# A change to a kernel

A Trainium2 kernel in raw Bass. Each change is traced through the code before it is run; then its result is given, and at the end why.

## The inputs

From the reference program:

~~~python
D_MODEL = 1024
BATCH = 1
SEQ = 512
DEPTH = 1
PLE_DIM = 256
N_HEADS = 8
HEAD_DIM = 64
N_KV_HEADS = 2
HEADS_PER_GROUP = N_HEADS // N_KV_HEADS
L_CMP = 32
D_STRIDE = 16
CMP_HIDDEN = 256
L_SLC = 64
N_SEL = 16
WINDOW = 512
Q_BLOCK = 128
N_BUCKETS = 32
MAX_EXACT = N_BUCKETS // 2
MAX_DISTANCE = 128
D_CONV = D_MODEL // 2
CONV_WIDTH = 31
D_FF = 2816
FFN_CONV_WIDTH = 3
EPS = 1e-6
NEG = -1e30
FORCE = 1e4
N_CONV_IN = 2 * D_CONV
N_Q = N_HEADS * HEAD_DIM
N_KV = 6 * N_KV_HEADS * HEAD_DIM
N_NSA_GATE = 3 * N_HEADS
N_MERGE = 2 * D_MODEL
N_IN = N_CONV_IN + N_Q + N_KV + N_NSA_GATE + N_MERGE
_first_inputs = first_inputs
_narrow_inputs = first_inputs
DEPTH_2 = 2
N_MIXERS = 2
N_HYENA = (DEPTH_2 + 1) // 2
N_RWKV = DEPTH_2 // 2
RMS_EPS = 1e-6
HY_ORDER = 2
HY_N_PROJ = HY_ORDER + 1
HY_SHORT_CONV = 3
HY_EMB = 33
HY_BANDS = (HY_EMB - 1) // 2
HY_FILTER_WIDTH = 64
HY_DECAY_TARGET = 1e-2
HY_FAST_DECAY_PCT = 0.3
HY_SLOW_DECAY_PCT = 1.5
RW_HEAD = 64
RW_DECAY_LORA = 64
def setup_inputs(seed=0):
    out = dict(first_inputs(seed))
    for name, value in second_inputs(seed + 1).items():
        if name != "x":
            out[name + "_2"] = value
    for name, value in third_inputs(seed + 2).items():
        if name != "x":
            out[name + "_3"] = value
    return out
def setup_inputs(seed=0):
    import zlib
    import numpy as np
    out = dict(_drawn_inputs(seed))
    spreads = {}
    factors = {}
    for name, (base, spread) in spreads.items():
        noise = np.random.default_rng([zlib.crc32(name.encode()), seed]).standard_normal(out[name].shape)
        drawn = base * np.exp(spread * noise) if base else spread * noise
        out[name] = jnp.asarray(drawn.astype(out[name].dtype))
    for name, factor in factors.items():
        out[name] = (out[name] * factor).astype(out[name].dtype)
    return out
~~~

## The kernel

This version passes the check below. Parts that the changes do not touch are left out, as marked.

~~~python
from contextlib import ExitStack
import numpy as np
import concourse.bass as bass
from concourse import mybir
ALU = mybir.AluOpType
ACT = mybir.ActivationFunctionType
F32 = mybir.dt.float32
F32R = mybir.dt.float32r
U32 = mybir.dt.uint32
AX = mybir.AxisListType.X
P = 128
SEQ = 512
D = 1024
KT = D // P
JT = SEQ // P
SLOTS = 2
# ... lines 17 to 21 left out
EPS = 1e-6
# ... lines 23 to 25 left out
        self.eng, self.sem, self.base, self.n = eng, sem, 0, 0
    def start(self, base):
        self.base, self.n = base, 0
    def mark(self, ins):
        ins.then_inc(self.sem, 1)
        self.n += 1
        return self.n
    def settle(self, upto=None):
        self.eng.wait_ge(self.sem, self.base + (self.n if upto is None else upto))
# ... lines 35 to 50 left out
        self.nc, self.aps, self.layout, self.ctx = nc, aps, layout, ctx
        self.weights = aps["weights"]
        self.total = self.weights.shape[0]
        self.first = 0
        self.cleared = []
        sb = self.sb
        self.ring = sb("weight_ring", [P, SLOTS, CHUNK])
        self.cols = sb("columns_sb", list(aps["columns"].shape))
        self.const = sb("constants_sb", list(aps["constants"].shape))
        self.banks = ctx.enter_context(nc.psum_tensor("banks", [P, 8, 512], F32))
        self.landed = [ctx.enter_context(nc.semaphore(f"weights_landed_{s}")) for s in range(SLOTS)]
        self.x = sb("residual", [P, KT, SEQ])
        self.hT = sb("normed", [P, KT, SEQ])
    def sb(self, name, shape, dt=F32, ctx=None):
        return (ctx or self.ctx).enter_context(self.nc.sbuf_tensor(name, shape, dt))
    def col(self, name, i=0, n=1):
        at = self.layout["columns"][name][0]
        return self.cols[:, bass.ds(i + at, n)] if not isinstance(i, int) else self.cols[:, at + i:at + i + n]
    def con(self, name):
        at, n = self.layout["constants"][name]
        return self.const[:, at:at + n]
    def slot(self, p):
        return (self.first + p) % SLOTS
    def chunk(self, p, k):
        return self.ring[:, self.slot(p), :].rearrange("p (k n) -> p k n", k=k)
    def arrived(self, pe, p, i):
        pe.wait_ge(self.landed[self.slot(p)], 16 * (i + (self.first + p) // SLOTS + 1))
    def feed(self, sp, count, used, per=1, base=0):
        def load(p, i):
            n = self.first + p + 2 * i
            if isinstance(i, int) and n + SLOTS >= self.total:
                return
            sp.wait_ge(used, base + per * (p + 2 * i + 1))
            sp.dma_start(self.ring[:, self.slot(p), :], self.weights[n + SLOTS]).then_inc(self.landed[self.slot(p)], 16)
        if self.first + count + SLOTS > self.total:
            for c in range(count):
                load(c % 2, c // 2)
        else:
            pairs(sp, count, load)
class Shared:
    pass
def stage(G, name, ctx, *semaphores):
    S = {s: G.nc.alloc_semaphore(f"{name}_{s}") for s in semaphores}
    def retire():
        for sem in G.cleared:
            G.nc.release_semaphore(sem)
        G.cleared = list(S.values())
        for sem in G.cleared:
            G.nc.gpsimd.sem_clear(sem)
    ctx.callback(retire)
    return S
# ... lines 102 to 110 left out
        mm = pe.matmul(G.banks[:, bank, :], G.con("ones"), sq[:, k, :], start=(k == 0), stop=(k == KT - 1))
# ... lines 112 to 121 left out
RMS = ("squared", "summed", "mean_done", "root_done", "rstd_done", "h_ready")
def project(pe, G, p, m, bank, rhs, k_tiles=KT, first_wait=None):
# ... lines 124 to 127 left out
        mm = pe.matmul(G.banks[:, bank, :], w[:, k, m * P:(m + 1) * P], rhs[:, k, :],
                       start=(k == 0), stop=(k == k_tiles - 1))
# ... lines 130 to 139 left out
def feed_forward(G, name, gain, taps, act_func, shift=0, keep=1.0):
    nc = G.nc
    conv = taps is not None
    chunks = UP_CHUNKS + DOWN_CHUNKS
    up_halves, down_halves = 2 * UP_CHUNKS, FT // 2
    half = CHUNK // 2
    with ExitStack() as ctx:
        S = stage(G, name, ctx, *RMS, "h_high", "h_split", "rounded", "split", "gate_val", "gate_free", "value_free", "centre", "tap",
                  "activated", "hidden", "tile_high", "tile_split", "down_used", "down_done", "added")
        gT = G.sb(name + "_hidden", [P, FT, SEQ], ctx=ctx)
        sq = gT[:, 0:KT, :]
        rstd = G.sb(name + "_rstd", [P, SEQ], ctx=ctx)
        gc = G.sb(name + "_gate", [P, 2, SEQ], ctx=ctx)
        vc = G.sb(name + "_value", [P, 2, SEQ], ctx=ctx)
        w_parts = [G.sb(name + "_weights_" + part, [P, 2, half], F32R, ctx=ctx) for part in ("high", "low")]
        h_parts = [G.sb(name + "_in_" + part, [P, KT, SEQ], F32R, ctx=ctx) for part in ("high", "low")]
        of = G.x if gain is None else G.hT
# ... lines 157 to 172 left out
                pool.tensor_tensor(parts[1], landed, parts[0].bitcast(F32), ALU.subtract).then_inc(S["split"], 1)
            def chunk(p, i):
                for h in range(2):
                    low(p, i, h, True)
# ... lines 177 to 213 left out
        def _(act):
            def high(p, i, h, up):
                G.arrived(act, p, i)
                landed, parts = landed_half(p, h, up)
                act.activation(parts[0], landed, ACT.Copy).then_inc(S["rounded"], 1)
# ... lines 219 to 228 left out
            def chunk(p, i):
                for h in range(2):
                    t = 4 * i + 2 * p + h
                    b = 4 * p + 2 * h
                    act.wait_ge(S["gate_val"], 8 * i + 4 * p + 2 * h + 2)
                    high(1 - p, i + p, h, isinstance(i, int) is False or 2 * i + p + 1 < UP_CHUNKS)
                    act.wait_ge(S["hidden"], t + 1)
                    if conv:
                        act.activation(gc[:, h, :], G.banks[:, b, :], ACT.Identity, bias=G.col(taps, 8 * t + 3),
                                       scale=G.col(taps, 8 * t + 2 - shift)).then_inc(S["centre"], 1)
                        act.activation(vc[:, h, :], G.banks[:, b + 1, :], ACT.Identity, bias=G.col(taps, 8 * t + 7),
                                       scale=G.col(taps, 8 * t + 6 - shift)).then_inc(S["centre"], 1)
                        act.wait_ge(S["gate_free"], 4 + t + 1)
                        act.activation(gc[:, h, :], gc[:, h, :], act_func).then_inc(S["activated"], 1)
                    else:
                        act.activation(gc[:, h, :], G.banks[:, b, :], act_func).then_inc(S["activated"], 1)
# ... lines 245 to 257 left out
        def _(dve):
            dve.sem_inc(S["gate_free"], 4)
            dve.sem_inc(S["value_free"], 4)
            dve.sem_inc(S["hidden"], 2)
# ... lines 262 to 265 left out
                dve.tensor_tensor(h_parts[1][:, k, :], of[:, k, :], h_parts[0][:, k, :].bitcast(F32), ALU.subtract).then_inc(S["h_split"], 1)
# ... lines 267 to 271 left out
            def chunk(p, i):
                for h in range(2):
                    t = 4 * i + 2 * p + h
                    b = 4 * p + 2 * h
                    if conv:
                        dve.wait_ge(S["centre"], 2 * t + 2)
                        for s, (tap, to, of) in enumerate(sides):
                            for q, buf in enumerate((gc, vc)):
                                if s == 1:
                                    dve.wait_ge(S["tap"], 2 * t + q + 1)
                                ins = dve.scalar_tensor_tensor(
# ... lines 283 to 295 left out
                    dve.tensor_tensor(gT[:, t, :], gc[:, h, :], value, ALU.mult).then_inc(S["hidden"], 1)
# ... lines 297 to 309 left out
class Layout:
    def __init__(self):
        self.chunks, self.column_parts, self.columns, self.n_columns = [], [], {}, 0
        self.constant_parts, self.constants, self.n_constants = [], {}, 0
    def chunk(self, *parts):
        c = np.zeros((P, CHUNK), np.float32)
        at = 0
        for part in parts:
            c[:part.shape[0], at:at + part.shape[1]] = part
            at += part.shape[1]
        assert at <= CHUNK
        self.chunks.append(c)
# ... lines 322 to 324 left out
    def column_chunks(self, w, order=None):
        if order is not None:
            w = w[:, order]
        for c in range(0, w.shape[1], 512):
            self.chunk(self.matrix(w[:, c:c + 512]))
# ... lines 330 to 333 left out
        self.columns[name] = (self.n_columns, value.shape[1])
# ... lines 335 to 341 left out
        self.constants[name] = (self.n_constants, value.shape[1])
# ... lines 343 to 352 left out
HEADS, GROUPS, DH = 8, 2, 64
PER_GROUP = HEADS // GROUPS
L_CMP, D_STRIDE = 32, 16
N_CMP = (SEQ - L_CMP) // D_STRIDE + 1
TAPS = 31
CT = 4
BIAS_W = 896
BIAS_ROW = 1024
def lay_first(L, a):
    w_in = a["w_in"][0]
    tile = lambda at, t: at + t * P + np.arange(P)
    q0, kv0, ng0, mg0 = 1024, 1536, 2304, 2328
    for c in range(2):
        L.column_chunks(w_in, np.concatenate([tile(0, 2 * c), tile(512, 2 * c), tile(0, 2 * c + 1), tile(512, 2 * c + 1)]))
    d = np.arange(DH)
    L.column_chunks(w_in, np.concatenate([q0 + (g * PER_GROUP + t) * DH + d for t in range(PER_GROUP) for g in range(GROUPS)]))
# ... lines 369 to 377 stand in the diff
    L.column_chunks(a["w_out"][0])
    L.column_chunks(a["w_up"][0], L.up_order())
    L.row_chunks(a["w_down"][0])
    L.column_chunks(a["w_ple_gate"][0])
    L.chunk(L.matrix(a["w_ple"][0]))
    L.vector("norm_mix", a["norm_mix"][0])
    L.column("conv_w", a["conv_dw_w"][0].reshape(TAPS, CT, P).transpose(2, 1, 0).reshape(P, CT * TAPS))
# ... lines 385 to 396 left out
    b = np.where(m < 16, m, np.minimum(far, 31))
    b = np.where(n < 0, 32, b)
    return (np.arange(33)[:, None] == b[None]).astype(np.float32)
def front(G, T):
# ... lines 401 to 413 stand in the diff
        work = G.sb("front_work", [P, CT, SEQ], ctx=ctx)
        onehot = work[0:33, 0:2, :].rearrange("p a n -> p (a n)")
        rows = work[0:HEADS, 2:4, :].rearrange("p a n -> p (a n)")
        rstd = G.sb("front_rstd", [P, SEQ], ctx=ctx)
        sg = G.sb("front_glu_gate", [P, 2, SEQ], ctx=ctx)
        w2 = G.sb("cmp_w2", [P, 2, 2, DH], ctx=ctx)
        bias = G.sb("cmp_bias", [P, 2, 4], ctx=ctx)
        hid = G.sb("cmp_hidden", [P, 2, 2, GROUPS, N_CMP], ctx=ctx)
# ... lines 422 to 428 stand in the diff
        landed = lambda n: column_unit(G, chunk_of(n), n % 4)
        mg_bank = lambda f: 7 - 7 * (f % 2)
# ... lines 431 to 445 stand in the diff
            sp.wait_ge(S["stored"], 16 * COPIES)
            sp.wait_ge(S["summed"], 1)
            for h in range(HEADS):
                sp.dma_start(T.W[:, h, :], bass.AP(tensor=rows_dram, offset=h * COPIES * BIAS_ROW + P - 1,
# ... lines 450 to 487 stand in the diff
                        pe.wait_ge(ready, k + 1)
# ... lines 489 to 506 stand in the diff
                    mm = exact_product(pe, out, [x[:, k, j * P:(j + 1) * P] for x in T.h_parts],
# ... lines 508 to 559 stand in the diff
            arrived(pe, CONV_OUT)
            pe.wait_ge(S["silu_done"], CT)
            pe.wait_ge(S["kv_done"], 2)
            for m in range(KT):
                if m == 0:
                    pe.wait_ge(S["mg_done"], 8)
                project(pe, G, CONV_OUT, m, m, work, k_tiles=CT).then_inc(S["out_done"], 1)
        @block.scalar
        def _(act):
# ... lines 569 to 571 left out
                act.activation(x_squared[:, k, :], G.x[:, k, :], ACT.Square).then_inc(S["squared"], 1)
            def high(n):
                if n % 4 == 0:
                    arrived(act, chunk_of(n))
# ... lines 576 to 584 stand in the diff
                act.activation(T.h_parts[0][:, k, :], G.hT[:, k, :], ACT.Copy).then_inc(S["h_high"], 1)
# ... lines 586 to 593 stand in the diff
                    act.activation(sg[:, n // 2 % 2, :], G.banks[:, n, :], ACT.Sigmoid).then_inc(S["gate_done"], 1)
                elif 8 <= n < 12:
                    act.activation(T.qT[:, n - 8, :], G.banks[:, n % 8, :], ACT.Copy, scale=-DH ** -0.5).then_inc(S["evacuated"], 1)
                elif 12 <= n < 16:
                    m = n - 12
                    for odd in range(2):
                        of_rows = slice(64 * odd, 64 * odd + 64)
                        of = bass.AP(tensor=G.banks[of_rows, 4 + m, odd:odd + 1].tensor, offset=G.banks[of_rows, 4 + m, odd:odd + 1].offset,
                                     ap=[G.banks[of_rows, 4 + m, :].ap[0], [2, L_CMP // 2], [D_STRIDE, N_CMP]])
                        ins = act.activation(T.kcol[of_rows, m // 2, :, m % 2, 0:N_CMP], of, ACT.Copy)
# ... lines 604 to 623 stand in the diff
                   .then_inc(S["hidden_bias"], 1)
                act.wait_ge(S["hidden_bias"], s + 1)
                for m in range(2):
                    for g in range(GROUPS):
                        act.activation(hid[:, s, m, g, :], half[s][:, m, g, 0:N_CMP], ACT.Gelu_apprx_tanh,
# ... lines 629 to 651 stand in the diff
            for t in range(CT):
                act.wait_ge(S["scaled"], t + 1)
                act.activation(work[:, t, :], T.conv[:, t, :], ACT.Silu, bias=G.col("conv_ln_b", t), scale=G.col("conv_ln_g", t))\
                   .then_inc(S["silu_done"], 1)
            merge_gate(7)
# ... lines 657 to 663 stand in the diff
                dve.tensor_tensor(T.h_parts[1][:, k, :], G.hT[:, k, :], T.h_parts[0][:, k, :].bitcast(F32), ALU.subtract).then_inc(S["h_split"], 1)
            for s, name in enumerate(("pe_k", "pe_v")):
                for g in range(GROUPS):
                    dve.tensor_copy(T.kcol[:, s, :, g, N_CMP], G.col(name, 0, L_CMP // 2)).then_inc(S["padded"], 1)
            dve.wait_ge(S["padded"], 1)
            done = Link(dve, S["tap_done"])
# ... lines 670 to 701 stand in the diff
            for t in range(CT):
                dve.tensor_tensor(T.conv[:, t, :], T.conv[:, t, :], rstd[:, :], ALU.mult).then_inc(S["scaled"], 1)
            for m in range(KT):
                dve.wait_ge(S["out_done"], m + 1)
                dve.wait_ge(S["mg_done"], m + 1)
                dve.tensor_tensor(G.hT[:, m, :], G.banks[:, m, :], G.hT[:, m, :], ALU.mult).then_inc(S["mixed"], 1)
        G.first += 11
def attention(G, T):
    nc = G.nc
    CMP, SLC, WIN = range(3)
    units = [(j, b, g) for j in range(JT) for b in (SLC, WIN, CMP) for g in range(GROUPS)]
    U = len(units)
    width = lambda u: N_CMP if units[u][1] == CMP else P * (units[u][0] + 1)
    PER_HEAD = 2
    W_UNITS = PER_HEAD * PER_GROUP
    STEPS = U // PER_HEAD
    with ExitStack() as ctx:
        S = stage(G, "attn", ctx, "staged", "scored", "lowest", "expd", "turned", "copied", "weighed",
                  "inverted", "coefficient", "combined", "rounded", "split", "mg_sum", "mg_done")
        sc = G.sb("attn_scores", [P, 2, SEQ], ctx=ctx)
        pT = G.sb("attn_probs_T", [P, 2, SEQ], ctx=ctx)
        stat = G.sb("attn_stats", [P, 3, U], ctx=ctx)
        lowest, total, coef = (stat[:, n, :] for n in range(3))
        block = ctx.enter_context(nc.Block())
        SCORE, TURN, OUT, MG = 0, 2, 4, 6
        parts = lambda f: [w[:, f % 2, :].rearrange("p (k n) -> p k n", k=KT) for w in T.w_parts]
# ... lines 728 to 738 stand in the diff
            def scores(u, i):
                j, b, g = units[u]
                n = U * i + u
                rows = slice(g * DH, (g + 1) * DH)
# ... lines 743 to 756 left out
            def values(u, i):
# ... lines 758 to 763 left out
                cols = slice(g * DH, (g + 1) * DH)
                if b == CMP:
                    pe.matmul(out, pT[0:N_CMP, u % 2, 0:P], T.vc[0:N_CMP, cols], start=True, stop=True).then_inc(S["weighed"], 1)
                else:
                    for s in range(j + 1):
                        at = (b - 1) * P + g * DH
                        mm = pe.matmul(out, pT[:, u % 2, s * P:(s + 1) * P], T.vtok[:, s, at:at + DH],
# ... lines 771 to 807 stand in the diff
                s = sc[:, u % 2, 0:width(u)]
                act.activation(s, s, ACT.Exp, bias=lowest[:, u:u + 1], scale=-1.0, accum_out=total[:, u:u + 1]).then_inc(S["expd"], 1)
            def copy(u, i):
                n = U * i + u
# ... lines 812 to 814 left out
                j, b, g = units[u]
                rows, cols = (N_CMP, P) if b == CMP else (P, width(u))
                act.activation(pT[0:rows, u % 2, 0:cols], G.banks[0:rows, TURN + u % 2, 0:cols], ACT.Copy).then_inc(S["copied"], 1)
# ... lines 818 to 836 stand in the diff
            def bias(u, i):
                j, b, g = units[u]
                n = U * i + u
# ... lines 840 to 850 left out
            def combine(u, i):
# ... lines 852 to 864 left out
                else:
                    dve.wait_ge(S["combined"], n)
                    ins = dve.scalar_tensor_tensor(out=o, in0=out, scalar=coef[:, u:u + 1], in1=o, op0=ALU.mult, op1=ALU.add)
# ... lines 868 to 874 left out
def merge_branches(G, T):
    nc = G.nc
    with ExitStack() as ctx:
        S = stage(G, "mix", ctx, "turned", "copied", "opened", "attn_done", "gated", "mixed", "mixed_high", "mixed_split",
                  "rounded", "split", "out_done", "added")
# ... lines 880 to 882 left out
        parts = lambda n: [w[:, n % 2, :].rearrange("p (k n) -> p k n", k=KT) for w in T.w_parts]
        landed = lambda n: column_unit(G, 1 + n // 4, n % 4)
# ... lines 885 to 897 left out
                pool.tensor_copy(parts(n)[0], landed(n)).then_inc(S["rounded"], 1)
                pool.wait_ge(S["rounded"], n + 1)
                pool.tensor_tensor(parts(n)[1], landed(n), parts(n)[0].bitcast(F32), ALU.subtract).then_inc(S["split"], 1)
# ... lines 901 to 932 left out
        def _(dve):
            def split(m):
                dve.wait_ge(S["mixed_high"], m + 1)
                dve.tensor_tensor(T.h_parts[1][:, m, :], G.hT[:, m, :], T.h_parts[0][:, m, :].bitcast(F32), ALU.subtract)\
                   .then_inc(S["mixed_split"], 1)
# ... lines 938 to 955 left out
        S = stage(G, "ple", ctx, *RMS, "p_loaded", "gate_sum", "gate_done", "embedded", "gated", "added")
        pT = G.sb("ple_pT", [P, 2, SEQ], ctx=ctx)
        sg = G.sb("ple_gate", [P, KT, SEQ], ctx=ctx)
        rstd = G.sb("ple_rstd", [P, SEQ], ctx=ctx)
# ... lines 960 to 1000 left out
        S = stage(G, name, ctx, *RMS)
        sq = G.sb(name + "_squares", [P, KT, SEQ], ctx=ctx)
        rstd = G.sb(name + "_rstd", [P, SEQ], ctx=ctx)
# ... lines 1004 to 1016 left out
        T = Shared()
        T.spread = G.nc.alloc_semaphore("bias_spread")
        T.W = G.sb("bias_tiles", [P, HEADS, BIAS_W], ctx=ctx)
        T.qT = G.sb("qT", [P, PER_GROUP, SEQ], ctx=ctx)
        T.kcol = G.sb("compress_columns", [P, 2, L_CMP // 2, GROUPS, N_CMP + 1], ctx=ctx)
        T.ksw = G.sb("keys_T", [P, 2, SEQ], ctx=ctx)
        T.vtok = G.sb("values", [P, JT, 256], ctx=ctx)
        T.gates = G.sb("branch_gates", [P, JT, 3 * HEADS], ctx=ctx)
        T.kcT = G.sb("compressed_keys_T", [P, N_CMP], ctx=ctx)
        T.vc = G.sb("compressed_values", [P, GROUPS * DH], ctx=ctx)
        T.h_parts = [G.sb("first_in_" + part, [P, KT, SEQ], F32R, ctx=ctx) for part in ("high", "low")]
        T.w_parts = [G.sb("first_weights_" + part, [P, 2, UNIT], F32R, ctx=ctx) for part in ("high", "low")]
# ... lines 1029 to 1032 left out
        T.o = G.sb("attn_out", [P, JT, SEQ], ctx=ctx)
        T.mgB = G.sb("merge_gates", [P, KT, SEQ], ctx=ctx)
# ... lines 1035 to 1070 left out
    tables = [L.matrix(t) for t in dft_tables()]
# ... lines 1072 to 1105 left out
        S = stage(G, "filt", ctx, "decay_loaded", "layer_sum", "step", "sine_in", "sine_done", "filter_sum", "scaled", "added",
                  "spectra", "even_copied", "joined")
# ... lines 1108 to 1110 left out
        both = G.sb("filt_sum_difference", [P, 2, 2, JT, HALF_D], ctx=ctx)
# ... lines 1112 to 1213 left out
        S = stage(G, "hyin", ctx, *RMS, "edges", "tile_sum", "biased", "centre", "left", "right", "product", "h_high", "h_split", "rounded", "split")
        sq = T.uT
        z = G.sb("hyin_z", [P, 4, SEQ + 2], ctx=ctx)
        rstd, c = T.x0T[:, 0, :], T.x0T[:, 4:8, :]
# ... lines 1218 to 1232 left out
                pool.tensor_tensor(parts[1], landed, parts[0].bitcast(F32), ALU.subtract).then_inc(S["split"], 1)
# ... lines 1234 to 1236 left out
            def chunk(p, i):
                for m in range(4):
                    pe.wait_ge(S["biased"], 8 * i + 4 * p + m + 1)
                    pe.wait_ge(S["split"], 4 * i + 2 * p + m // 2 + 1)
                    w = landed_half(m // 2)[1]
                    for k in range(KT):
                        if p == m == 0:
                            pe.wait_ge(S["h_split"], k + 1)
                        mm = exact_product(pe, G.banks[:, 4 * p + m, :], [x[:, k, m % 2 * P:(m % 2 + 1) * P] for x in w],
                                           [x[:, k, :] for x in h_parts], start=(k == 0), stop=(k == KT - 1))
                    mm.then_inc(S["tile_sum"], 1)
# ... lines 1248 to 1251 left out
            def high(n):
                G.arrived(act, n // 2 % 2, n // 4)
                landed, parts = landed_half(n)
                act.activation(parts[0], landed, ACT.Copy).then_inc(S["rounded"], 1)
# ... lines 1256 to 1277 left out
                dve.tensor_tensor(h_parts[1][:, k, :], G.hT[:, k, :], h_parts[0][:, k, :].bitcast(F32), ALU.subtract).then_inc(S["h_split"], 1)
            def convolve(p, i, m, n, to):
                b = z[:, m, :]
                dve.wait_ge(S["biased"], 8 + n + 1)
                dve.tensor_scalar(to, b[:, 1:SEQ + 1], G.col("hy_conv", 5 * n + 1), G.col("hy_conv", 5 * n + 3),
                                  ALU.mult, ALU.add).then_inc(S["centre"], 1)
                dve.wait_ge(S["centre"], n + 1)
                dve.scalar_tensor_tensor(out=to, in0=b[:, 0:SEQ], scalar=G.col("hy_conv", 5 * n), in1=to,
                                         op0=ALU.mult, op1=ALU.add).then_inc(S["left"], 1)
                dve.wait_ge(S["left"], n + 1)
                dve.scalar_tensor_tensor(out=to, in0=b[:, 2:SEQ + 2], scalar=G.col("hy_conv", 5 * n + 2), in1=to,
                                         op0=ALU.mult, op1=ALU.add).then_inc(S["right"], 1)
# ... lines 1290 to 2293 left out
            def convolve(h, s):
                for m in range(4):
                    at = 6 * (4 * h + 16 * s + m)
                    dve.wait_ge(S["biased"], 8 * h + 4 * s + m + 1)
                    if s:
                        dve.wait_ge(S["silu_done"], 8 * h + m + 1)
                    for tap in range(M_TAPS):
                        of = z[:, m, tap:tap + SEQ]
                        if tap == 0:
                            step(dve.tensor_scalar(cv[:, m, :], of, G.col("m_conv", at), G.col("m_conv", at + 4), ALU.mult, ALU.add))
                            continue
                        ins = dve.scalar_tensor_tensor(out=cv[:, m, :], in0=of, scalar=G.col("m_conv", at + tap), in1=cv[:, m, :],
                                                       op0=ALU.mult, op1=ALU.add)
                        if tap < M_TAPS - 1:
                            step(ins)
                    ins.then_inc(S["conv_done"], 1)
# ... lines 2310 to 2786 left out
~~~

## The check

Each version is built for the chip and then run in the instruction-level simulator with its race detector on. The run must end, and the outputs must be finite and agree with the reference within bounds. A version can fail by a data race, a semaphore race, a deadlock, NaN or inf, wrong values, a read of memory that it has not written, or a refusal by the build. The simulator fills memory that was never written with NaN and refuses most reads of bytes that still belong to an earlier tile.

## Change 1, to the kernel above

~~~diff
--- before.py
+++ after.py
@@ -369,9 +369,10 @@
     L.column_chunks(w_in, np.concatenate([kv0 + (s * GROUPS + g) * DH + d for s in (0, 1) for g in range(GROUPS) for _ in range(2)]))
     L.column_chunks(w_in, np.concatenate([kv0 + s * P + np.arange(P) for s in (2, 4, 3, 5)]))
     L.chunk(L.matrix(np.ascontiguousarray(w_in[:, ng0:ng0 + 24])), L.matrix(a["w_ck2"][0]), L.matrix(a["w_cv2"][0]))
+    L.column_chunks(w_in[:, mg0:mg0 + 512])
     L.chunk(L.matrix(a["w_ck1"][0]))
     L.chunk(L.matrix(a["w_cv1"][0]))
-    L.column_chunks(w_in[:, mg0:mg0 + D])
+    L.column_chunks(w_in[:, mg0 + 512:mg0 + D])
     L.row_chunks(a["w_conv_out"][0])
     L.column_chunks(w_in[:, mg0 + D:mg0 + 2 * D])
     L.row_chunks(a["w_attn_out"][0])
@@ -401,13 +402,13 @@
     nc = G.nc
     COPIES = 16
     rows_dram = nc.dram_tensor("bias_rows", [HEADS, COPIES, BIAS_ROW], F32, kind="Internal")
-    PROJECTED, MERGE = 5, 2
-    GATES, HIDDEN, MG, CONV_OUT = 5, 6, 8, 10
-    UNITS = 4 * PROJECTED + 4 * MERGE
-    chunk_of = lambda n: n // 4 if n < 4 * PROJECTED else MG + n // 4 - PROJECTED
+    PROJECTED, MERGE = 20, 8
+    BY_POOL, BY_DVE = 6, 22
+    GATES, MG_0, HIDDEN, MG_1, CONV_OUT, MG_2 = 5, 6, 7, 9, 10, 11
+    chunk_of = lambda n: (0, 1, 2, 3, 4, MG_0, MG_1, MG_2)[n // 4]
     with ExitStack() as ctx:
-        S = stage(G, "front", ctx, *RMS, "x_0", "x_1", "x_2", "x_3", "tables", "onehot", "looked_up", "rows_done", "stored",
-                  "h_high", "h_split", "rounded", "split", "tile_done", "gate_done", "glu_done", "evacuated", "padded", "tap_done",
+        S = stage(G, "front", ctx, *RMS, "x_0", "x_1", "x_2", "x_3", "constants", "columns", "onehot", "looked_up", "rows_done", "stored",
+                  "h_high", "h_split", "rounded", "split_by_pool", "split_by_dve", "split_ahead", "tile_done", "gate_done", "glu_done", "evacuated", "padded", "tap_done",
                   "gates_sum", "gates_done", "w2_copied", "hidden_sum", "hidden_bias", "hidden_done", "kv_sum", "kv_done",
                   "mg_sum", "mg_done", "conv_sum", "conv_mean", "centred", "conv_squared", "squares_sum", "var_done", "conv_root",
                   "conv_rstd", "scaled", "silu_done", "out_done", "mixed")
@@ -422,7 +423,8 @@
         x_squared = T.W[:, :, :].rearrange("p h n -> p (h n)")[:, 0:KT * SEQ].rearrange("p (k n) -> p k n", k=KT)
         mean = sg[:, 0, :]
         block = ctx.enter_context(nc.Block())
-        half = [G.banks[:, 1 + s, 0:4 * 32].rearrange("p (m g c) -> p m g c", m=2, g=GROUPS) for s in range(2)]
+        GATE_BANK, HIDDEN_BANK, KEY_BANK, VALUE_BANK, MEAN_BANK, SQUARE_BANK = 4, 5, 2, 3, 4, 5
+        half = [G.banks[:, HIDDEN_BANK + s, 0:4 * 32].rearrange("p (m g c) -> p m g c", m=2, g=GROUPS) for s in range(2)]
         chunk = lambda c, k: G.chunk(c, k)
         arrived = lambda eng, c: G.arrived(eng, c % 2, c // 2)
         parts = lambda n: [w[:, n % 2, :].rearrange("p (k n) -> p k n", k=KT) for w in T.w_parts]
@@ -431,15 +433,15 @@
         @block.sync
         def _(sp):
             x = G.aps["x"].rearrange("(k p) n -> p k n", p=P)
+            sp.dma_start(G.const[:, :], G.aps["constants"]).then_inc(S["constants"], 16)
             sp.dma_start(G.x[:, 0:2, :], x[:, 0:2, :]).then_inc(S["x_0"], 16)
             sp.dma_start(G.x[:, 2:4, :], x[:, 2:4, :]).then_inc(S["x_1"], 16)
-            sp.dma_start(G.const[:, :], G.aps["constants"]).then_inc(S["tables"], 16)
             sp.dma_start(G.x[:, 4:6, :], x[:, 4:6, :]).then_inc(S["x_2"], 16)
             sp.dma_start(G.x[:, 6:8, :], x[:, 6:8, :]).then_inc(S["x_3"], 16)
-            sp.dma_start(G.cols[:, :], G.aps["columns"]).then_inc(S["tables"], 16)
+            sp.dma_start(G.cols[:, :], G.aps["columns"]).then_inc(S["columns"], 16)
+            sp.dma_start(G.ring[:, 0, :], G.weights[0]).then_inc(G.landed[0], 16)
             sp.dma_start(onehot, G.aps["buckets"]).then_inc(S["onehot"], 16)
-            for s in range(SLOTS):
-                sp.dma_start(G.ring[:, s, :], G.weights[s]).then_inc(G.landed[s], 16)
+            sp.dma_start(G.ring[:, 1, :], G.weights[1]).then_inc(G.landed[1], 16)
             sp.wait_ge(S["rows_done"], 2)
             for c in range(COPIES):
                 sp.dma_start(rows_dram.ap()[:, c, :], rows).then_inc(S["stored"], 16)
@@ -450,38 +452,43 @@
                                                    ap=[[BIAS_ROW - P // COPIES, COPIES], [-1, P // COPIES], [1, BIAS_W]]))\
                   .then_inc(T.spread, 16)
             first = G.first
-            for c in range(PROJECTED):
-                G.feed(sp, 1, S["split"], per=4, base=4 * c)
+            G.feed(sp, 1, S["split_by_pool"], base=3)
+            G.first += 1
+            for c in range(1, 5):
+                G.feed(sp, 1, S["split_by_dve"], base=4 * c - 3)
                 G.first += 1
             sp.wait_ge(S["w2_copied"], 2)
             G.feed(sp, 1, S["gates_sum"])
             G.first += 1
+            G.feed(sp, 1, S["split_by_dve"], base=PROJECTED + 3 - BY_POOL)
+            G.first += 1
             for s in range(2):
                 G.feed(sp, 1, S["hidden_sum"], base=s)
                 G.first += 1
-            for c in range(MERGE):
-                G.feed(sp, 1, S["split"], per=4, base=4 * (PROJECTED + c))
-                G.first += 1
+            G.feed(sp, 1, S["split_by_dve"], base=PROJECTED + 7 - BY_POOL)
+            G.first += 1
             G.feed(sp, 1, S["out_done"], per=KT)
             G.first = first
         @block.gpsimd
         def _(pool):
-            for n in range(UNITS):
+            for n in (*range(BY_POOL), *range(BY_POOL + BY_DVE, PROJECTED + MERGE + 2)):
                 pool.wait_ge(S["rounded"], n + 1)
-                pool.tensor_tensor(parts(n)[1], landed(n), parts(n)[0].bitcast(F32), ALU.subtract).then_inc(S["split"], 1)
+                pool.tensor_tensor(parts(n)[1], landed(n), parts(n)[0].bitcast(F32), ALU.subtract)\
+                    .then_inc(S["split_by_pool" if n < BY_POOL else "split_ahead"], 1)
         @block.tensor
         def _(pe):
-            pe.wait_ge(S["tables"], 32)
+            pe.wait_ge(S["constants"], 16)
             for k in range(KT):
                 pe.wait_ge(S["squared"], k + 1)
                 mm = pe.matmul(G.banks[:, 7, :], G.con("ones"), x_squared[:, k, :], start=(k == 0), stop=(k == KT - 1))
             mm.then_inc(S["summed"], 1)
-            pe.wait_ge(S["onehot"], 16)
-            for n in range(2):
-                pe.matmul(G.banks[0:HEADS, 5 + n, :], G.col("rel_bias", 0, HEADS)[0:33, :], onehot[:, n * 512:(n + 1) * 512],
-                          start=True, stop=True).then_inc(S["looked_up"], 1)
+            def split(n):
+                if n < BY_POOL:
+                    pe.wait_ge(S["split_by_pool"], n + 1)
+                else:
+                    pe.wait_ge(S["split_by_dve"], n + 1 - BY_POOL)
             def unit(n, bank, ready=None):
-                pe.wait_ge(S["split"], n + 1)
+                split(n)
                 w = parts(n)
                 for k in range(KT):
                     if ready is not None:
@@ -489,18 +496,36 @@
                     mm = exact_product(pe, G.banks[:, bank, :], [x[:, k, :] for x in w], [x[:, k, :] for x in T.h_parts],
                                        start=(k == 0), stop=(k == KT - 1))
                 return mm
-            for n in range(18):
+            for n in range(16):
                 if n == 5:
                     pe.wait_ge(S["rows_done"], 2)
                 if n == 8:
                     pe.wait_ge(S["glu_done"], 2)
                 if n == 12:
                     pe.wait_ge(S["glu_done"], 4)
-                if n == 16:
+                unit(n, n % 8, S["h_split"] if n == 0 else None).then_inc(S["tile_done"], 1)
+                if n == 0:
+                    pe.wait_ge(S["columns"], 16)
+                    pe.wait_ge(S["onehot"], 16)
+                    for c in range(2):
+                        pe.matmul(G.banks[0:HEADS, 5 + c, :], G.col("rel_bias", 0, HEADS)[0:33, :], onehot[:, c * 512:(c + 1) * 512],
+                                  start=True, stop=True).then_inc(S["looked_up"], 1)
+            arrived(pe, GATES)
+            w = G.ring[:, G.slot(GATES), 0:KT * 24].rearrange("p (k n) -> p k n", k=KT)
+            for m in range(2):
+                if m == 0:
                     pe.wait_ge(S["evacuated"], 2)
-                unit(n, n % 8, S["h_split"] if n == 0 else None).then_inc(S["tile_done"], 1)
-            pe.wait_ge(S["split"], 20)
-            pe.wait_ge(S["evacuated"], 4)
+                unit(16 + m, m).then_inc(S["tile_done"], 1)
+                if m == 0:
+                    pe.wait_ge(S["evacuated"], 5)
+                for j in range(2 * m, 2 * m + 2):
+                    for k in range(KT):
+                        mm = pe.matmul(G.banks[:, GATE_BANK, j * 24:(j + 1) * 24], G.hT[:, k, j * P:(j + 1) * P], w[:, k, :],
+                                       start=(k == 0), stop=(k == KT - 1))
+            mm.then_inc(S["gates_sum"], 1)
+            split(18)
+            split(19)
+            pe.wait_ge(S["evacuated"], 8)
             for j in range(JT):
                 out = G.banks[:, 2 + j // 2, (j % 2) * 256:(j % 2) * 256 + 256].rearrange("p (u n) -> p u n", u=2)
                 for k in range(KT):
@@ -508,52 +533,45 @@
                                        [x[:, :, k * P:(k + 1) * P] for x in T.w_parts], start=(k == 0), stop=(k == KT - 1))
                 if j % 2:
                     mm.then_inc(S["tile_done"], 1)
-            pe.wait_ge(S["evacuated"], 10)
-            arrived(pe, GATES)
-            w = G.ring[:, G.slot(GATES), 0:KT * 24].rearrange("p (k n) -> p k n", k=KT)
-            for j in range(JT):
-                for k in range(KT):
-                    mm = pe.matmul(G.banks[:, 0, j * 24:(j + 1) * 24], G.hT[:, k, j * P:(j + 1) * P], w[:, k, :],
-                                   start=(k == 0), stop=(k == KT - 1))
-            mm.then_inc(S["gates_sum"], 1)
-            for s in range(2):
-                arrived(pe, HIDDEN + s)
-                w = chunk(HIDDEN + s, 16)
-                for m in range(2):
-                    for l in range(16):
-                        mm = pe.matmul(G.banks[:, 1 + s, m * 64:(m + 1) * 64], w[:, l, m * P:(m + 1) * P],
-                                       T.kcol[:, s, l, :, :], start=(l == 0), stop=(l == 15))
-                    if m:
-                        mm.then_inc(S["hidden_sum"], 1)
             def merge_unit(f):
                 if f == 1:
-                    pe.wait_ge(S["gates_done"], 1)
+                    pe.wait_ge(S["evacuated"], 9)
                 if f >= 2:
                     pe.wait_ge(S["mg_done"], f - 1)
-                unit(4 * PROJECTED + f, mg_bank(f)).then_inc(S["mg_sum"], 1)
-            merge_unit(0)
-            merge_unit(1)
-            pe.wait_ge(S["hidden_done"], 8)
-            for g in range(GROUPS):
-                for m in range(2):
-                    pe.matmul(G.banks[g * DH:(g + 1) * DH, 3, 0:N_CMP], w2[:, 0, m, :], hid[:, 0, m, g, :],
-                              start=(m == 0), stop=(m == 1))
-                for m in range(2):
-                    mm = pe.matmul(G.banks[0:N_CMP, 4, g * DH:(g + 1) * DH], hid[:, 1, m, g, :], w2[:, 1, m, :],
-                                   start=(m == 0), stop=(m == 1))
-            mm.then_inc(S["kv_sum"], 1)
-            merge_unit(2)
-            merge_unit(3)
+                unit(PROJECTED + f, mg_bank(f)).then_inc(S["mg_sum"], 1)
+            def hidden(s, m):
+                if m == 0:
+                    arrived(pe, HIDDEN + s)
+                w = chunk(HIDDEN + s, 16)
+                for l in range(16):
+                    mm = pe.matmul(G.banks[:, HIDDEN_BANK + s, m * 64:(m + 1) * 64], w[:, l, m * P:(m + 1) * P],
+                                   T.kcol[:, s, l, :, :], start=(l == 0), stop=(l == 15))
+                if m:
+                    mm.then_inc(S["hidden_sum"], 1)
+            for f in range(4):
+                merge_unit(f)
+                hidden(f // 2, f % 2)
             pe.wait_ge(S["tap_done"], TAPS * CT)
+            pe.wait_ge(S["gates_done"], 1)
             for t in range(CT):
-                mm = pe.matmul(G.banks[:, 5, :], G.con("ones"), T.conv[:, t, :], start=(t == 0), stop=(t == CT - 1))
+                mm = pe.matmul(G.banks[:, MEAN_BANK, :], G.con("ones"), T.conv[:, t, :], start=(t == 0), stop=(t == CT - 1))
             mm.then_inc(S["conv_sum"], 1)
             merge_unit(4)
             merge_unit(5)
+            pe.wait_ge(S["hidden_done"], 8)
+            pe.wait_ge(S["evacuated"], 12)
+            for g in range(GROUPS):
+                for m in range(2):
+                    pe.matmul(G.banks[g * DH:(g + 1) * DH, KEY_BANK, 0:N_CMP], w2[:, 0, m, :], hid[:, 0, m, g, :],
+                              start=(m == 0), stop=(m == 1))
+                for m in range(2):
+                    mm = pe.matmul(G.banks[0:N_CMP, VALUE_BANK, g * DH:(g + 1) * DH], hid[:, 1, m, g, :], w2[:, 1, m, :],
+                                   start=(m == 0), stop=(m == 1))
+            mm.then_inc(S["kv_sum"], 1)
             pe.wait_ge(S["centred"], CT)
             for t in range(CT):
                 pe.wait_ge(S["conv_squared"], t + 1)
-                mm = pe.matmul(G.banks[:, 6, :], G.con("ones"), work[:, t, :], start=(t == 0), stop=(t == CT - 1))
+                mm = pe.matmul(G.banks[:, SQUARE_BANK, :], G.con("ones"), work[:, t, :], start=(t == 0), stop=(t == CT - 1))
             mm.then_inc(S["squares_sum"], 1)
             merge_unit(6)
             merge_unit(7)
@@ -576,9 +594,6 @@
                 act.activation(parts(n)[0], landed(n), ACT.Copy).then_inc(S["rounded"], 1)
             act.wait_ge(S["mean_done"], 1)
             act.activation(rstd[:, :], rstd[:, :], ACT.Sqrt).then_inc(S["root_done"], 1)
-            for n in range(2):
-                act.wait_ge(S["looked_up"], n + 1)
-                act.activation(rows[:, n * 512:(n + 1) * 512], G.banks[0:HEADS, 5 + n, :], ACT.Copy, scale=-1.0).then_inc(S["rows_done"], 1)
             high(0)
             for k in range(KT):
                 act.wait_ge(S["h_ready"], k + 1)
@@ -586,8 +601,12 @@
             high(1)
             for n in range(18):
                 act.wait_ge(S["tile_done"], n + 1)
-                if n + 2 < 4 * PROJECTED:
-                    high(n + 2)
+                high(n + 2)
+                if n == 0:
+                    for c in range(2):
+                        act.wait_ge(S["looked_up"], c + 1)
+                        act.activation(rows[:, c * 512:(c + 1) * 512], G.banks[0:HEADS, 5 + c, :], ACT.Copy, scale=-1.0)\
+                           .then_inc(S["rows_done"], 1)
                 if n < 8 and n % 2:
                     if n >= 4:
                         act.wait_ge(S["glu_done"], n // 2 - 1)
@@ -604,20 +623,21 @@
                     ins.then_inc(S["evacuated"], 1)
                 elif n >= 16:
                     act.activation(T.ksw[:, n - 16, :], G.banks[:, n % 8, :], ACT.Copy).then_inc(S["evacuated"], 1)
-            for m in range(2):
-                act.wait_ge(S["tile_done"], 18 + m + 1)
-                act.activation(T.vtok[:, 2 * m:2 * m + 2, :], G.banks[:, 2 + m, :].rearrange("p (j n) -> p j n", j=2),
-                               ACT.Copy).then_inc(S["evacuated"], 1)
             arrived(act, GATES)
             for s in range(2):
                 at = KT * 24 + s * 2 * DH
                 act.activation(w2[:, s, :, :], G.ring[:, G.slot(GATES), at:at + 2 * DH].rearrange("p (m n) -> p m n", m=2), ACT.Copy)\
                    .then_inc(S["w2_copied"], 1)
             act.wait_ge(S["gates_sum"], 1)
-            act.activation(T.gates[:, :, :], G.banks[:, 0, 0:JT * 24].rearrange("p (j n) -> p j n", j=JT), ACT.Sigmoid)\
+            act.activation(T.gates[:, :, :], G.banks[:, GATE_BANK, 0:JT * 24].rearrange("p (j n) -> p j n", j=JT), ACT.Sigmoid)\
                .then_inc(S["gates_done"], 1)
-            high(4 * PROJECTED)
-            high(4 * PROJECTED + 1)
+            for m in range(2):
+                act.wait_ge(S["tile_done"], 18 + m + 1)
+                if m:
+                    high(PROJECTED)
+                    high(PROJECTED + 1)
+                act.activation(T.vtok[:, 2 * m:2 * m + 2, :], G.banks[:, 2 + m, :].rearrange("p (j n) -> p j n", j=2),
+                               ACT.Copy).then_inc(S["evacuated"], 1)
             def hidden(s):
                 act.wait_ge(S["hidden_sum"], s + 1)
                 act.activation(bias[:, s, :].rearrange("p (m g) -> p m g", m=2), half[s][:, :, :, N_CMP], ACT.Copy)\
@@ -629,23 +649,22 @@
                                        bias=bias[:, s, 2 * m + g:2 * m + g + 1]).then_inc(S["hidden_done"], 1)
             def merge_gate(f):
                 act.wait_ge(S["mg_sum"], f + 1)
-                if f + 2 < 4 * MERGE:
-                    high(4 * PROJECTED + f + 2)
+                high(PROJECTED + f + 2)
                 act.activation(G.hT[:, f, :], G.banks[:, mg_bank(f), :], ACT.Sigmoid).then_inc(S["mg_done"], 1)
-            hidden(0)
-            hidden(1)
             merge_gate(0)
             merge_gate(1)
-            act.wait_ge(S["kv_sum"], 1)
-            act.activation(T.kcT[:, :], G.banks[:, 3, 0:N_CMP], ACT.Copy).then_inc(S["kv_done"], 1)
-            act.activation(T.vc[0:N_CMP, :], G.banks[0:N_CMP, 4, 0:GROUPS * DH], ACT.Copy).then_inc(S["kv_done"], 1)
             merge_gate(2)
+            hidden(0)
             merge_gate(3)
+            hidden(1)
             for t in range(CT):
                 act.wait_ge(S["centred"], t + 1)
                 act.activation(work[:, t, :], T.conv[:, t, :], ACT.Square).then_inc(S["conv_squared"], 1)
             merge_gate(4)
             merge_gate(5)
+            act.wait_ge(S["kv_sum"], 1)
+            act.activation(T.kcT[:, :], G.banks[:, KEY_BANK, 0:N_CMP], ACT.Copy).then_inc(S["kv_done"], 1)
+            act.activation(T.vc[0:N_CMP, :], G.banks[0:N_CMP, VALUE_BANK, 0:GROUPS * DH], ACT.Copy).then_inc(S["kv_done"], 1)
             act.wait_ge(S["var_done"], 1)
             act.activation(rstd[:, :], rstd[:, :], ACT.Sqrt).then_inc(S["conv_root"], 1)
             merge_gate(6)
@@ -657,7 +676,8 @@
         @block.vector
         def _(dve):
             dve.memset(T.apad[:, :, 0:TAPS - 1], 0.0).then_inc(S["padded"], 1)
-            dve.wait_ge(S["tables"], 32)
+            dve.wait_ge(S["columns"], 16)
+            dve.wait_ge(S["constants"], 16)
             rms_dve(dve, G, S, rstd, 7, "norm_mix", G.hT)
             for k in range(KT):
                 dve.wait_ge(S["h_high"], k + 1)
@@ -670,32 +690,51 @@
             def glu(t):
                 dve.wait_ge(S["gate_done"], t + 1)
                 dve.tensor_tensor(T.apad[:, t, TAPS - 1:], G.banks[:, 2 * t, :], sg[:, t % 2, :], ALU.mult).then_inc(S["glu_done"], 1)
-            def convolve(tiles):
-                for tap in range(TAPS):
-                    for t in tiles:
-                        of, w = T.apad[:, t, tap:tap + SEQ], G.col("conv_w", t * TAPS + tap)
-                        if tap == 0:
-                            done.mark(dve.tensor_scalar(T.conv[:, t, :], of, w, G.col("conv_dw_b", t), ALU.mult, ALU.add))
-                        else:
-                            done.settle(done.n - len(tiles) + 1)
-                            done.mark(dve.scalar_tensor_tensor(out=T.conv[:, t, :], in0=of, scalar=w, in1=T.conv[:, t, :],
-                                                               op0=ALU.mult, op1=ALU.add))
-            for t in range(CT):
-                glu(t)
-                if t % 2:
-                    dve.wait_ge(S["glu_done"], t + 1)
-                if t == 3:
-                    convolve(range(CT))
+            def convolve(first, last):
+                for n in range(first, last):
+                    both, tap, t = n // (2 * TAPS), n % (2 * TAPS) // 2, n // (2 * TAPS) * 2 + n % 2
+                    of, w = T.apad[:, t, tap:tap + SEQ], G.col("conv_w", t * TAPS + tap)
+                    if tap == 0:
+                        dve.wait_ge(S["glu_done"], 2 * both + 2)
+                        done.mark(dve.tensor_scalar(T.conv[:, t, :], of, w, G.col("conv_dw_b", t), ALU.mult, ALU.add))
+                    else:
+                        done.settle(n - 1)
+                        done.mark(dve.scalar_tensor_tensor(out=T.conv[:, t, :], in0=of, scalar=w, in1=T.conv[:, t, :],
+                                                           op0=ALU.mult, op1=ALU.add))
+            def split(n):
+                dve.wait_ge(S["rounded"], n + 1)
+                dve.tensor_tensor(parts(n)[1], landed(n), parts(n)[0].bitcast(F32), ALU.subtract).then_inc(S["split_by_dve"], 1)
+            ALL, EACH = TAPS * CT, 5
+            glu(0)
+            glu(1)
+            at = 0
+            for n in range(4, 18):
+                split(n + 2)
+                if n in (5, 7):
+                    glu(n // 2)
+                convolve(at, at + EACH)
+                at += EACH
+            convolve(at, at + 16)
+            at += 16
+            split(PROJECTED)
+            split(PROJECTED + 1)
+            for f in range(4):
+                convolve(at, min(at + 2 * EACH, ALL))
+                at = min(at + 2 * EACH, ALL)
+                split(PROJECTED + f + 2)
+            convolve(at, ALL)
             dve.wait_ge(S["conv_sum"], 1)
-            dve.tensor_scalar(mean, G.banks[:, 5, :], 1.0 / (CT * P), None, ALU.mult).then_inc(S["conv_mean"], 1)
+            dve.tensor_scalar(mean, G.banks[:, MEAN_BANK, :], 1.0 / (CT * P), None, ALU.mult).then_inc(S["conv_mean"], 1)
             dve.wait_ge(S["conv_mean"], 1)
             for t in range(CT):
                 dve.tensor_tensor(T.conv[:, t, :], T.conv[:, t, :], mean, ALU.subtract).then_inc(S["centred"], 1)
+            split(PROJECTED + 6)
+            split(PROJECTED + 7)
             dve.wait_ge(S["gates_done"], 1)
             seen = T.gates[:, 0, :].rearrange("p (h b) -> p h b", b=3)[:, :, 0]
             dve.tensor_scalar(seen, seen, G.con("seen_cmp"), None, ALU.mult).then_inc(S["gates_done"], 1)
             dve.wait_ge(S["squares_sum"], 1)
-            dve.tensor_scalar(rstd[:, :], G.banks[:, 6, :], 1.0 / (CT * P), EPS, ALU.mult, ALU.add).then_inc(S["var_done"], 1)
+            dve.tensor_scalar(rstd[:, :], G.banks[:, SQUARE_BANK, :], 1.0 / (CT * P), EPS, ALU.mult, ALU.add).then_inc(S["var_done"], 1)
             dve.wait_ge(S["conv_root"], 1)
             dve.reciprocal(rstd[:, :], rstd[:, :]).then_inc(S["conv_rstd"], 1)
             dve.wait_ge(S["conv_rstd"], 1)
@@ -728,11 +767,14 @@
         landed = lambda f: column_unit(G, f // 4, f % 4)
         @block.sync
         def _(sp):
-            G.feed(sp, 2, S["split"], per=4)
+            G.feed(sp, 1, S["split"], base=1)
+            G.first += 1
+            G.feed(sp, 1, S["split"], base=5)
+            G.first -= 1
         @block.gpsimd
         def _(pool):
-            for f in range(W_UNITS):
-                pool.wait_ge(S["rounded"], f + 1)
+            for f in range(2, W_UNITS):
+                pool.wait_ge(S["rounded"], f - 1)
                 pool.tensor_tensor(parts(f)[1], landed(f), parts(f)[0].bitcast(F32), ALU.subtract).then_inc(S["split"], 1)
         @block.tensor
         def _(pe):
@@ -771,37 +813,29 @@
                                        start=(s == 0), stop=(s == j))
                     mm.then_inc(S["weighed"], 1)
             def merge_gate(f, k):
-                if k == 0:
-                    pe.wait_ge(S["split"], f + 1)
-                    if f >= 2:
-                        pe.wait_ge(S["mg_done"], f - 1)
+                if k == 0 and f >= 2:
+                    pe.wait_ge(S["split"], f - 1)
+                    pe.wait_ge(S["mg_done"], f - 1)
                 w = parts(f)
                 mm = exact_product(pe, G.banks[:, MG + f % 2, :], [x[:, k, :] for x in w], [x[:, k, :] for x in T.h_parts],
                                    start=(k == 0), stop=(k == KT - 1))
                 if k == KT - 1:
                     mm.then_inc(S["mg_sum"], 1)
-            LATE = 4
             for n in range(PER_GROUP * U + 2):
                 if n < PER_GROUP * U:
                     scores(n % U, n // U)
-                if n >= LATE:
-                    at = n - LATE
-                    for t in range(at * KT // STEPS, (at + 1) * KT // STEPS):
-                        if t < W_UNITS * KT:
-                            merge_gate(t // KT, t % KT)
+                    for t in range(n * KT // STEPS, (n + 1) * KT // STEPS):
+                        merge_gate(t // KT, t % KT)
                 if 1 <= n <= PER_GROUP * U:
                     turn((n - 1) % U, (n - 1) // U)
                 if n >= 2:
                     values((n - 2) % U, (n - 2) // U)
-            for t in range((PER_GROUP * U + 2 - LATE) * KT // STEPS, W_UNITS * KT):
-                merge_gate(t // KT, t % KT)
         @block.scalar
         def _(act):
             def high(f):
                 if f % 4 == 0:
                     G.arrived(act, f // 4, 0)
-                if f >= 2:
-                    act.wait_ge(S["mg_sum"], f - 1)
+                act.wait_ge(S["mg_sum"], f - 1)
                 act.activation(parts(f)[0], landed(f), ACT.Copy).then_inc(S["rounded"], 1)
             def exps(u, i):
                 act.wait_ge(S["lowest"], U * i + u + 1)
@@ -818,19 +852,16 @@
             def merge_gate(f):
                 act.wait_ge(S["mg_sum"], f + 1)
                 act.activation(T.mgB[:, f, :], G.banks[:, MG + f % 2, :], ACT.Copy).then_inc(S["mg_done"], 1)
-            high(0)
-            high(1)
             for n in range(PER_GROUP * U + 1):
                 if n < PER_GROUP * U:
                     exps(n % U, n // U)
                 if n >= 1:
                     copy((n - 1) % U, (n - 1) // U)
                 f = n // STEPS - 1
-                if n % STEPS == 6 and f >= 0:
+                if n % STEPS == 1 and f >= 0:
                     merge_gate(f)
                     if f + 2 < W_UNITS:
                         high(f + 2)
-            merge_gate(W_UNITS - 1)
         @block.vector
         def _(dve):
             dve.wait_ge(T.spread, 16 * HEADS)
~~~

### Trace

1. Hunks in order.
- `lay_first`: the first 512 merge-gate columns become chunk 6; `w_ck1`, `w_cv1` become 7 and 8; the other 512 columns become 9; `w_conv_out` is 10; the second merge half is 11 and 12.
- `front` constants: `MG_0, HIDDEN, MG_1, CONV_OUT, MG_2 = 6, 7, 9, 10, 11`; `BY_POOL, BY_DVE = 6, 22`; new semaphores.
- Banks: gates 4, hidden 5 and 6, key 2, value 3, mean 4, square 5.
- sync: load order, and feeds on `split_by_pool`/`split_by_dve`.
- gpsimd: units 0..5 and 28, 29.
- tensor, scalar, vector: reordered; the vector engine makes splits 6..27.
- `attention`: units 0, 1 are prepared in front; feeds, waits and the `merge_gate` schedule shift.

2. Chunk counts. Front consumes chunks 0..10 and `G.first += 11` stays. The sync feeds are 1+4+1+1+2+1+1 = 11. Chunk 11 is then attention's first. `chunk_of(28)` = entry 7 = `MG_2` = 11, and units 28, 29 are its quarters 0 and 1, as attention expects.

3. Feeds against use of each chunk. With base b the wait is b+1.
- Chunk 0: pool split >= 4, so units 0..3 are split. Each split follows `rounded`, so ACT has read too.
- Chunks 1..4: `base=4*c-3`, waits 2, 6, 10, 14. dve count 2 is unit 7, the last of chunk 1. Units 4 and 5 are split by pool: is their read of chunk 1 ordered? Unit 7's `high(7)` waits `tile_done` >= 6, unit 5, for which PE waited `split_by_pool` 6. That closes it. Count 14 is unit 19, the last of chunk 4.
- Chunk 5: `w2_copied` 2 and `gates_sum` 1.
- Chunk 6: base 17, wait 18 = unit 23.
- Chunks 7, 8: `hidden_sum` 1, 2.
- Chunk 9: base 21, wait 22 = unit 27.
- Chunk 10: `out_done` 8. Chunk 12's load goes to the slot of chunk 10, and chunk 11's comes from chunk 9's feed. Correct.

4. Does a feed order create a cycle? Chunk 7 loads after chunk 5 is released, and needs `gates_sum`. Chunk 6 loads after unit 19 is split (wait 14). PE issues `gates_sum` after unit 17, whose waits are `arrived(GATES)`, loaded when chunk 3 is released (unit 15 split). This is before unit 16. Chunk 8 loads after unit 23; chunk 9 after `hidden_sum` 1; chunk 10 after `hidden_sum` 2; chunk 11 after unit 27.

5. Scalar in the first loop. `high(n+2)` writes `parts(n+2)` after `tile_done` n+1, when PE finished unit n. The slot's earlier split reader was before PE's unit. For n = 0, `high(2)`, then `looked_up`. PE issues `looked_up` after unit 0, banks 5 and 6; bank 5 unit waits `rows_done` 2. `rows` lies in `work[0:8, 2:4]`, `onehot` in `work[0:33, 0:2]`; disjoint. Bank 7's first unit is 7; mean read of bank 7 precedes `h_ready`, hence `h_split`.
`high(18)` at n = 16 waits `tile_done` 17, `high(19)` waits 18.

6. PE waits. Units 8..11 use banks 0..3 after `glu_done` 2, 12..15 use banks 4..7 after `glu_done` 4. But banks 0..3 hold gate pairs: glu(0) reads bank 0 and glu(1) bank 2; banks 1, 3 are sigmoid sources, read before. Unit 16 writes bank 0 after `evacuated` 2; unit 17 bank 1. `evacuated` counts: units 8..11 give 1..4, 12..15 give 5..8, 16, 17 give 9, 10, `vtok` 11, 12. Gate bank 4 after `evacuated` 5, unit 12 out. Before units 18, 19 in banks 2 and 3, `evacuated` 8 covers 4. The four-region gate group in bank 4 uses `start` per 24-column region; each k loop finishes before the next starts, so clearing bits harms nothing.

7. The j loop for gates: m = 0 does j 0, 1; m = 1 does 2, 3; `gates_sum` after the last. Hidden banks 5, 6: `evacuated` 8 closes units 13 and 14. `mg_bank`: f even gives 7, odd gives 0. f = 0 into bank 7: unit 15 evacuated 8. f = 1 into bank 0: wait `evacuated` 9, unit 16 read. Later f wait `mg_done` f-1.

8. T.w_parts reuse for 20, 21: the j loop reads both slots, and `tile_done` reaches 20 only with j = 3. ACT issues `high(PROJECTED)` in m = 1 after waiting 20. The wait for `vtok` 1 is after 19. Correct. `high(20)` writes slot 0; PE done. `arrived` is called for n % 4 == 0, chunk 6.
Merge unit f: `high(20+f+2)` after `mg_sum` f+1; at f = 7, `high(29)`; at f = 6, `high(28)`, which needs chunk 11, loaded after unit 27 split. Unit 27 is split by dve `split(PROJECTED + 7)`. Order there matters.

9. DVE order against PE. DVE: glu(0), glu(1), then for n = 4: `split(6)`, convolve 0..5. `split(6)` needs `rounded` 7, from `high(6)` in ACT n = 4, needing `tile_done` 5. PE unit 4 needs `split_by_pool` 5. At ACT n = 5 (n>=4, odd) `glu_done` 1 is required; n = 7 requires `glu_done` 2. DVE n = 5: `split(7)` then `glu(2)`, which needs `gate_done` 3 from ACT n = 5, available. n = 7: `split(9)`, `rounded` 10 from `high(9)` at ACT n = 7, before its sigmoid; `glu(3)` follows. PE unit 8 needs `glu_done` 2 and split(8); unit 12 needs `glu_done` 4, fine. Convolve tap 0 of the second pair at index 62: n = 4 + 12 = 16, glu done.
The loop ends with n = 17, `split(19)`, at = 70. Then 16 gives 86. `split(20)`, `split(21)`. f = 0: to 96, split 22; f = 1: 106, 23; f = 2: 116, 24; f = 3: 124, 25. `ALL` = 124.

10. Convolution chain. For index n in a pair, t alternates; the same tile's previous step is n-2, which is count n-1. `done.settle(n-1)` waits exactly that. At n = 64 in the second pair, previous is 62, count 63 = n-1. Tap 0 of tile t writes only. `tap_done` reaches 124, which PE awaits. Is the `done` wait able to be met by a later increment out of order? DVE's queue is strict FIFO, so counts arrive in order.
Glu reads in convolve: `glu_done` 2 or 4 is waited. The padding is memset on `T.apad`; `padded` >= 1 is waited, while later `padded` increments are same-engine in order.

11. Vector tail. `conv_sum` wait, `conv_mean`, centred, `split(26)`, `split(27)`. PE after `conv_sum`: merge_unit(4), (5) need splits 24, 25, already issued. `hidden_done` 8, `kv_sum`, then `centred` 4, `conv_squared`, `squares_sum`; merge_unit(6) needs split 26, which needs `high(26)` in ACT `merge_gate(4)`. ACT before that waits `centred` 1..4: DVE gives centred before `split(26)`. `high(27)` is in `merge_gate(5)`, needs `mg_sum` 6, PE ungated. No cycle.
ACT: merge_gate 0, 1, 2, hidden(0), merge_gate 3, hidden(1). PE: mu0, hid(0,0), mu1, hid(0,1), mu2, hid(1,0), mu3, hid(1,1). Hidden(0) at ACT waits `hidden_sum` 1, ready before mu2. mu3 waits `mg_done` 2. mu2 needs split 22, from `high(22)` in merge_gate(0). Fine. Chunk 7 arrival depends on `gates_sum`; chunk 8 on `split` 23, from `high(23)` in merge_gate(1): hid(1,0) follows mu2; DVE split 23 sits after convolve 106, no PE dependence. Chunk 9 for `high(24)` in merge_gate(2): needs `hidden_sum` 1, which PE gives before mu2, while sync first waits for chunk 6's release, split 23. Closed.

12. Bank reuse. Mean bank 4 after `gates_done` 1 (ACT read). Square bank 5 after `hidden_done` 8: hidden(0) reads of bank 5 are done. Key and value banks 2, 3 after `evacuated` 12. CONV_OUT writes banks 0..7: bank 4 mean read precedes `centred`, bank 5 read by `var_done` precedes `scaled`, `silu_done`; kv by `kv_done` 2; banks 0, 7 by `mg_done` 8.
`hT` overwrite: ACT `merge_gate(0)` writes `G.hT[:, 0, :]` after `mg_sum` 1. Gate matmuls read `G.hT`, earlier on PE, and PE completes in order. DVE's h_split reads of `hT` precede. Closed.
`gates_done` is incremented by both ACT and DVE: DVE waits 1 before adding, so ordered.
`sg[:, 0]` as `mean` is written after `conv_sum`; glu reads were DVE-earlier. `work` as Square output after `rows` stored: T.W DMA waits `stored`; the ACT writes to `work` in rows 0..7 at t = 2, 3 need the `stored` DMAs to have finished reading.

13. Is that DMA read ordered before the ACT write at `conv_squared`? Sync waits `stored` 256 before the feeds, so chunk 2's load is issued only afterwards; ACT's `arrived` on chunk 2 orders it. The `onehot` reads are ordered by `looked_up`. Closed.

14. The `T.W` spread DMA waits `summed` 1, which covers PE's `x_squared` reads. `rel_bias` needs `columns` 16, waited. ACT uses `G.col` only late, after `h_ready` from DVE, which waited `columns`. DVE's `rms_dve` uses `norm_mix` after both waits. Constant wait by PE is kept.

15. Pool's tail: units 28, 29 wait `rounded` 29, 30, incrementing `split_ahead`. Nobody in front waits on `split_ahead`. Is PE in `attention` ordered behind it? `nc.Block()` ends between stages, and `ctx.callback(retire)` clears previous semaphores on gpsimd, after pool's own queue. The block was entered in the same `ExitStack`, so its exit comes before `retire`. Attention's `merge_gate` for f = 0, 1 waits on nothing, so it leans on the Block's end barrier as `T.qT` and `T.gates` do. GpSimd's cores are not ordered by position, but the barrier drains at the end of the block; the Trainium skill says drain waits for the engine to go fully idle. The Block body is not printed.
`high(28)`, in `merge_gate(6)`, writes slot 0 after `mg_sum` 7; `high(29)` slot 1 after `mg_sum` 8. PE then runs only CONV_OUT. Does chunk 11 arrive? Slot (11 % 2) = 1, freed by unit 27, no wait on `out_done`. Closed.

16. Attention feeds. Chunk 11: `base=1`, wait `split` 2, per=1, p = 0. Attention's splits are f = 2.. giving count f-1; f = 3 is count 2, the end of chunk 11. Pool alone produces them. Quarters 0 and 1 were read in front. Chunk 12: wait 6 = f 7. `G.first` is 11 then 12, and returns. Weight index 13, 14. `high(4)` calls `G.arrived(act, 1, 0)`: slot of 12. Correct.

17. Attention schedule. U = 4*3*2 = 24, STEPS = 12, 96 steps. t per n: n*8//12 to (n+1)*8//12, over n < 96 gives t 0..63, all 64. Unit f occupies n 12f..12f+11. ACT at n = 12(f+1)+1 does `merge_gate(f)`, then `high(f+2)`. For f = 7: n = 97, but the loop is `range(PER_GROUP * U + 1)` = 0..96, where PER_GROUP = 4 and U = 24 give 96.

18. So n reaches 96, and n % 12 == 1 with n = 97 is never met? 85 = 12*7+1 gives f = 6. The last, f = 7, would need 97. The trailing `merge_gate(W_UNITS - 1)` appears in the diff as a context line, or removed? The hunk reads `-            merge_gate(W_UNITS - 1)`: removed. Hence `T.mgB[:, 7, :]` may never be written, unless W_UNITS is smaller.19. Check of that count. The loop's test is `if n % STEPS == 1 and f >= 0` with `f = n // STEPS - 1`. Hits are n = 13, 25, 37, 49, 61, 73, 85, giving f = 0..6. The hunk header 19 to 16 lines agrees with four removed and one added, so no closing call remains. Before the change the hits n = 18..90 also gave f = 0..6 and the trailing call supplied f = 7. Now `T.mgB[:, 7, :]` has no writer in `attention`: `merge_gate` in the scalar block is its only printed writer. PE's last wait is `mg_done` 6 for f = 7, which is met, so nothing hangs in attention.

20. Who reads it? `T.mgB` is "merge_gates", `[P, KT, SEQ]` with KT = 8, made for `merge_branches`; its gating lines are left out. All eight model-dimension tiles need a gate, so tile 7 is read there. The allocation comes after the front tensors in the printed order, and may lie on bytes that front scratch held. Either way the read meets bytes never written as `mgB`.

21. Weighing. The front reorder closes everywhere traced; units 28 and 29 rest on the block's end. The missing evacuation of gate tile 7 is certain on every schedule. It should show as a read of unwritten or another tile's bytes in `merge_branches`; NaN propagation or wrong values are the lesser alternatives.

Verdict before the run: it reads memory that it has not written, or goes out of bounds (chance of passing: 4 in 100).

### Result

The version read memory that it had not written, or went out of bounds.

~~~text
RuntimeError: Attempt to read data for sbuf tensor merge_gates (id: 32) accessed memory that's potentially conflicting with
  - front_work (line 65, 
~~~

## Trying a fix

Steps 18 and 19 found this fault. `merge_gates` in the message is `T.mgB`, with tile 7 unwritten; `front_work` likely used those bytes earlier, though the message is cut after "line 65". A repair must supply the eighth `merge_gate`. The front's own `merge_gate(7)` is still present.

~~~diff
--- before.py
+++ after.py
@@ -863,4 +863,5 @@
                     if f + 2 < W_UNITS:
                         high(f + 2)
+            merge_gate(W_UNITS - 1)
         @block.vector
         def _(dve):
~~~

After the loop the scalar engine waits for `mg_sum` 8, which the tensor engine raises at n = 95, and copies bank 7 into `T.mgB[:, 7, :]`. The tensor engine waits for no `mg_done` above 6, so no cycle forms, and the new count 8 upsets no printed wait. Space is unchanged. The remaining risk is a second fault in the reordered front or in a left-out line of `merge_branches`; the traced waits there close. Chance of passing: 93 in 100.

The patched version passed the check.

The run confirms that the missing eighth copy was the fault, and the check found no second one behind it; the patched version was not run on a chip. The patch cures the fault: the gate for tile 7 is now written. It keeps all else of the change and adds only the wait that this copy needs. The printed code shows no other place to mend. The message itself names `front_work` as the tensor that the bytes read may conflict with; the lines of `merge_branches` that read them are left out.

## Why change 1 failed

The rule comes from the check's own text: most reads of bytes that still belong to an earlier tile are refused. Before the change, the closing `merge_gate(W_UNITS - 1)` protected these lines, because the loop never reached the last unit by itself.

By the code, a chip would be harmed too: the gate for tile 7 would be leftover bytes, not the eighth gate sum.

The trace in hindsight. The forecast was right. Steps 17 to 19 decided it. Step 17 has one false phrase, "Unit f occupies n 12f..12f+11". At n = 12f the range is 8f to (12f+1)·8//12 = 8f, which is empty, so the unit runs from 12f+1 to 12f+11. The finding does not depend on it. Step 18 leaves "unless W_UNITS is smaller" open, but the printed constants give 8.

Step 20 rested on left-out readers in `merge_branches`, and its overlap with front scratch was a guess, which the message then bore out. Step 15 rested on an unprinted Block body. The patched version keeps the front reorder and the unwaited `split_ahead`, and the simulator raised no objection to either; that settles nothing about the chip.

To carry over. When a software-pipelined loop's trigger offset moves and its epilogue call is removed, list every trip on which the trigger fires and check that the last unit's result is still copied out. A missing final evacuation need not hang if no later wait counts it.
